# A change to a kernel

A Trainium2 kernel in raw Bass. Each change is traced through the code before it is run; then its result is given, and at the end why.

## The inputs

From the reference program:

~~~python
D_MODEL = 1024
BATCH = 1
SEQ = 256
DEPTH = 2
N_MIXERS = 2
N_REC_LAYERS = (DEPTH + 1) // 2
N_ATT_LAYERS = DEPTH // 2
EPS = 1e-6
D_RNN = D_MODEL
RG_BLOCKS = 4
RG_BW = D_RNN // RG_BLOCKS
CONV_W = 4
RG_C = 8.0
H_ATT = 16
D_QK = 64
D_V = 64
D_LAT = 128
H_IDX = 8
D_IDX = 64
TOPK_MAX = 256
Q_BLOCK = 128
ATT_SCALE = D_QK ** -0.5
IDX_W_SCALE = (H_IDX ** -0.5) * (D_IDX ** -0.5)
ATT_IN_SPLITS = [H_ATT * D_QK,
                 H_ATT * D_QK + D_LAT,
                 H_ATT * D_QK + D_LAT + H_IDX * D_IDX,
                 H_ATT * D_QK + D_LAT + H_IDX * D_IDX + D_IDX]
ATT_IN_DIM = ATT_IN_SPLITS[-1] + H_IDX
NUM_BUCKETS = 32
MAX_DISTANCE = 128
MAX_EXACT = NUM_BUCKETS // 2
D_FF = 4 * D_MODEL
DEPTH_2 = 1
GRID_W = 64
CTX_LEN = 256
D_BRANCH = D_MODEL // 2
NA_HEAD_DIM = 64
NA_HEADS = D_BRANCH // NA_HEAD_DIM
WIN_ROWS = 8
WIN_COLS = 16
Q_COLS = 16
BAND_COLS = min(Q_COLS + WIN_COLS, GRID_W)
SHORT_CONV_W = 3
CONF_CONV_W = 31
N_BRANCH = 3
NEG_INF = -1e30
def setup_inputs(seed=0):
    out = dict(first_inputs(seed))
    for name, value in second_inputs(seed + 1).items():
        if name != "x":
            out[name + "_2"] = value
    return out
def setup_inputs(seed=0):
    import zlib
    import numpy as np
    out = dict(_drawn_inputs(seed))
    spreads = {}
    factors = {'rec_b_a': 8.0,
     'rec_b_x': 8.0,
     'att_kv_norm_g': 7.488,
     'ctx_2': 2.742,
     'q_norm_g_2': 8.0,
     'k_norm_g_2': 8.0,
     'rpb_2': 52.912,
     'conv_conf_b_2': 8.0,
     'ln_conf_g_2': 5.851,
     'ln_conf_b_2': 25.811}
    for name, (base, spread) in spreads.items():
        noise = np.random.default_rng([zlib.crc32(name.encode()), seed]).standard_normal(out[name].shape)
        drawn = base * np.exp(spread * noise) if base else spread * noise
        out[name] = __import__('jax').numpy.asarray(drawn.astype(out[name].dtype))
    for name, factor in factors.items():
        out[name] = (out[name] * factor).astype(out[name].dtype)
    return out
~~~

## The kernel

This version passes the check below. Parts that the changes do not touch are left out, as marked.

~~~python
from contextlib import ExitStack
import numpy as np
import concourse.bass as bass
from concourse import mybir
ADA_AT = [[], [], [0, 1, 2, 3], [4, 5, 6, 7], [8, 9, 10, 11]]
def plan():
    p = []
    p += [("B", "w_ada_2", 0, 256 * j) for j in ADA_AT[0]]
    p += [("B", "rec_w_in", 0, 1024 + 256 * j) for j in range(4)]
    p += [("R", "rec", 0, half) for half in range(2)]
    p += [("B", "rec_w_in", 0, 256 * j) for j in range(4)]
    p += [("D", "rec_w_out", 0, j) for j in range(4)]
    p += [("B", "w_ada_2", 0, 256 * j) for j in ADA_AT[2]]
    for layer in range(2):
# ... lines 15 to 19 left out
        if layer == 0:
            p += [("B", "w_ada_2", 0, 256 * j) for j in ADA_AT[3]]
            p += [("C", "att_w_in", 0, j) for j in (0, 1)]
# ... lines 23 to 26 left out
    p += [("Q", "w_in_2", 4 * i, 512 * c) for c in (1, 2, 0) for i in (0, 1)]
# ... lines 28 to 32 left out
    for br, name in ((1, "w_out_b_2"), (0, "w_out_a_2"), (2, "w_out_c_2")):
        if br == 2:
            p += [("B", "w_in_2", 0, 5120 + 256 * i) for i in (0, 1)]
        for n in (0, 1):
            p.append(("Q", name, 0, 512 * n))
            p += [("B", "w_in_2", 0, 5632 + 1024 * br + 512 * n + 256 * i) for i in (0, 1)]
    p += [("D", "w_o_2", 0, j) for j in range(4)]
    return p
WIDTH = {"B": 2048, "D": 2048, "Q": 2048, "C": 1056, "R": 2048}
COLS = {}
def columns():
# ... lines 44 to 50 stand in the diff
    ):
        out[name] = at
        at += n
    out["end"] = at
    return out
# ... lines 56 to 58 left out
        if isinstance(a, (list, tuple)):
            out += flat(a)
        elif a is not None:
            out.append(a)
    return out
# ... lines 64 to 69 stand in the diff
        self.eng, self.fn, self.after, self.cost, self.dma = eng, fn, flat(after), cost, dma
        self.ways = {eng: (fn, cost)}
        self.first, self.second = eng, None
        if other is not None:
            self.second = other[0]
            self.ways[other[0]] = other[1:]
        self.name, self.prio, self.table = name, prio, table
        self.signals = False
        self.value = 0
class Ring:
    def __init__(self, items):
        self.items, self.n, self.free = list(items), 0, {}
    def take(self):
        i = self.items[self.n % len(self.items)]
        self.n += 1
        return i, self.free.get(i, [])
    def give(self, i, *handles):
        self.free[i] = flat(handles)
# ... lines 88 to 92 left out
class Queues:
# ... lines 94 to 96 left out
    def add(self, eng, fn, after=(), cost=100, dma=None, name="", prio=0, table=None,
            other=None):
        op = Op(eng, fn, after, cost, dma, name, prio + self.bias, table, other)
        self.ops.append(op)
        return op
    def order(self, rounds=8):
        ops = self.ops
        for i, o in enumerate(ops):
# ... lines 105 to 109 left out
        for _ in range(rounds):
# ... lines 111 to 123 left out
    def tails(self, chain):
        state, order = {}, []
        for root in self.ops:
            if root in state:
                continue
            stack = [(root, 0)]
# ... lines 130 to 145 left out
    def pass_(self, chain):
# ... lines 147 to 151 left out
        free = {e: 0.0 for e in queues}
# ... lines 153 to 158 left out
        for _ in range(len(ops)):
# ... lines 160 to 169 left out
            if o.second is not None:
                f2 = max(free[o.second], o.at) + o.ways[o.second][1]
                if f2 + SWAP < t + o.ways[e][1]:
                    o.eng = e = o.second
                    t = max(free[e], o.at)
# ... lines 175 to 180 left out
            if e == "sp":
                free[e] = t + 60
                bus = max(t, bus) + cost
                o.end = bus + 2000
            else:
                free[e] = o.end = t + cost
# ... lines 187 to 193 left out
    def number(self, queues, sems):
# ... lines 195 to 199 left out
        for e, q in queues.items():
            for o in q:
                if o.dma is not None:
                    o.sem = o.dma
                    count[o.dma] = count.get(o.dma, 0) + 16
                    o.value = count[o.dma]
# ... lines 206 to 210 left out
    def write(self, e, engine, queue, sems):
        seen = {}
        for o in queue:
# ... lines 214 to 219 left out
                if seen.get(s, 0) < v:
                    engine.wait_ge(sems[s], v)
                    seen[s] = v
            last = o.fn(engine)
            if o.dma is not None:
# ... lines 225 to 231 stand in the diff
    PLAN = plan()
    Q = Queues()
    NRAW, NW = 3, 4
    base = [(nc.sbuf_base + 63) // 64 * 64]
    def sb(name, shape, dt=F32, at=None):
# ... lines 237 to 243 left out
    RAW = sb("RAW", [128, NRAW, 2048])
    WH = sb("WH", [128, NW, 2048], F32R)
# ... lines 246 to 250 left out
    XBh = sb("XBh", [128, 8, 256], F32R)
    XBl = sb("XBl", [128, 8, 256], F32R)
    CP = sb("CP", [128, C["end"]])
# ... lines 254 to 272 left out
    (SC, AR, ADA, CS, AB), arena = area(arena, [
        ("SC", [128, 8, 128], F32R), ("AR", [128, 256], F32), ("ADA", [128, 24, 2], F32),
        ("CS", [128, 2, 16], F32), ("AB", [128, 2, 8], F32)])
# ... lines 276 to 280 left out
    def cc(name, i=0, n=1):
        return CP[:, C[name] + i:C[name] + i + n]
    def dve(fn, after, n, kind="tt", **k):
        per = {"tt": 1.04, "cp": 0.52, "ts": 0.52, "stt": 1.04}[kind]
        fixed = {"tt": 70, "cp": 70, "ts": 130, "stt": 130}[kind]
        return Q.add("dve", fn, after, fixed + per * n, **k)
    def act(fn, after, n, ptr=False, **k):
        return Q.add("act", fn, after, 60 + 0.85 * n + (93 if ptr else 0), **k)
    def pool(fn, after, n, **k):
        return Q.add("pool", fn, after, 150 + 2.1 * n, **k)
    def pe(fn, after, cost, **k):
        return Q.add("pe", fn, after, cost, **k)
    def dma(dst, src, after, sem, nbytes, **k):
        return Q.add("sp", lambda e: e.dma_start(dst, src), after, nbytes / 360.0, dma=sem, **k)
    dma_sems = []
    def dsem(name):
        dma_sems.append(name)
        return name
    stack = ExitStack()
    PS = [stack.enter_context(nc.psum_tensor(f"ps{i}", [128, 512], F32)) for i in range(8)]
    free = {i: [] for i in range(8)}
    nh = dve(lambda e: e.memset(NH[:, :], -0.5), [], 8)
    ld_x = [dma(X[:, t, :], x[t * 128:(t + 1) * 128, :], [], dsem(f"x{t}"), 1 << 19, prio=1e8 - t * 2e7) for t in range(2)]
    ld_id = dma(CP[:, 0:128], cp[:, 0:128], [], dsem("id"), 1 << 16, prio=0.9e8)
    ld_rest = dma(CP[:, 128:C["end"]], cp[:, 128:C["end"]], [], dsem("cp"), 512 * (C["end"] - 128))
    ld_cp = [ld_id, ld_rest]
    gring = Ring([0, 1])
    gsems = [dsem("g0"), dsem("g1")]
    def load_g(i):
        s, fr = gring.take()
        return s, dma(GB[:, s, :], gb[i], fr, gsems[s], 1 << 19, prio=0 if i else 0.5e8)
    rsems = [dsem(f"raw{i}") for i in range(NRAW)]
# ... lines 313 to 315 left out
    def chunk(kind, name=None, parts=True):
# ... lines 317 to 324 left out
        ld = dma(RAW[:, r, 0:width], src, wring["read"].get(i - NRAW, []), rsems[r], 512 * width, name=f"ld{i}")
# ... lines 326 to 335 left out
        for a in range(2):
            h = width // 2
            sl = slice(a * h, (a + 1) * h)
            hi = act(lambda e, sl=sl: e.copy(WH[:, s, sl], RAW[:, r, sl]), [ld, rel], h, name=f"hi{i}",
# ... lines 340 to 356 left out
        last = None
# ... lines 358 to 376 left out
        last = after
# ... lines 378 to 416 left out
    def copyhl(dst, srcap, src_f, after, n, war=(), psum=False):
        dh, dl = dst
        hi = act(lambda e: e.copy(dh, srcap), [after, war], n,
# ... lines 420 to 425 left out
    def square_sum(src, n, scale, after, out=None):
# ... lines 427 to 444 left out
    def norm_to(xt, g, g_ld, xready, war, kdeps):
        xh, xl = xt
        used = []
        for t in range(2):
            acc, sq = [], []
            for n in range(2):
                a, o = square_sum(X[:, t, n * 512:(n + 1) * 512], 512, 1.0 / 32, [xready[t][n]])
# ... lines 452 to 455 left out
            for n in range(2):
                sl = slice(n * 512, (n + 1) * 512)
                o = dve(lambda e, sl=sl, t=t, r=r: e.scalar_tensor_tensor(
                    out=XN[:, t, sl], in0=X[:, t, sl], scalar=r, in1=GB[:, g, sl], op0=ALU.mult, op1=ALU.mult),
                    [p, g_ld, xready[t][n], xnfree[t]], 512, "stt")
# ... lines 461 to 471 left out
    def residual(last):
        out = [[None, None], [None, None]]
        for t in range(2):
            for n in range(2):
                b = 2 * t + n
                o = dve(lambda e, t=t, n=n, b=b: e.tensor_tensor(
                    X[:, t, n * 512:(n + 1) * 512], PS[b][:, :], X[:, t, n * 512:(n + 1) * 512], ALU.add),
                    [last[b]], 512)
                free[b] = [o]
                out[t][n] = o
        return out
    XA, XB = (XAh, XAl), (XBh, XBl)
    def kd():
        return {k: [] for k in range(8)}
    def finish(handles):
        so = dsem("out")
        for t in range(2):
            dma(out[t * 128:(t + 1) * 128, :], X[:, t, :], handles, so, 1 << 19, name="out")
    bring = {"r": Ring([0, 1, 2, 3, 4, 5, 6, 7])}
    def put(b, *handles):
        free[b] = flat(handles)
        if b > 5:
            tring.give(b, handles)
    def take():
        b, _ = bring["r"].take()
        return b, free[b] if b < 6 else tring.free.get(b, [])
    zsc = dve(lambda e: e.memset(SC[:, :, :].bitcast(F32), 0.0), [], 1024)
    CV = CP[:, C["c"]:C["c"] + 16]
    TH = CS[:, 0, :]
    SV = CS[:, 1, :]
    a1 = act(lambda e: e.activation(TH, CV, AF.Tanh, scale=0.5), [ld_cp], 16, table="exp")
    a2 = dve(lambda e: e.scalar_tensor_tensor(out=SV, in0=TH, scalar=1.0, in1=CV, op0=ALU.add, op1=ALU.mult), [a1], 16)
    a2 = dve(lambda e: e.tensor_scalar(SV, SV, 0.5, None, ALU.mult), [a2], 16)
    sc_ready = []
    for wch in range(2):
        s = SV[:, 8 * wch:8 * wch + 8]
        hi = act(lambda e, s=s, wch=wch: e.copy(SC[:, :, 2 * wch], s), [a2, zsc], 8)
        lo = dve(lambda e, s=s, wch=wch: e.tensor_tensor(SC[:, :, 2 * wch + 1], s, SC[:, :, 2 * wch].bitcast(F32), ALU.subtract),
                 [hi, zsc], 8)
# ... lines 511 to 517 stand in the diff
        o = None
        for half in range(2):
            def fn(e, half=half):
                for k in range(4 * half, 4 * half + 4):
                    h, l = passes(c, k * 256, 256)
                    e.matmul(PS[b][:, 0:256], SC[:, k, :], h, start=k == 0, stop=False)
                    last = e.matmul(PS[b][:, 0:256], SC[:, k, :], l, start=False, stop=k == 7)
# ... lines 525 to 542 stand in the diff
    (XR, XC, RT, IT, STn, AT), _ = area(arena, [
        ("XR", [128, 8, 260], F32), ("XC", [128, 8, 256], F32),
        ("RT", [128, 4, 512], F32), ("IT", [128, 4, 512], F32), ("STn", [128, 4, 512], F32),
        ("AT", [128, 4, 512], F32)])
    LM = stat(16 * 5)
# ... lines 548 to 553 left out
    o1 = small(lambda e: e.tensor_scalar(NL, cc("lam", 0, 8), -1.0, None, ALU.mult), ld_cp)
    o2 = small(lambda e: e.tensor_tensor(AL, NL, cc("lam", 0, 8), ALU.max), o1)
    o3 = act(lambda e: e.activation(EX, AL, AF.Exp, scale=-1.0), [o2], 8, table="exp")
    o4 = small(lambda e: e.tensor_scalar(DN, EX, 2.0, None, ALU.add), o3)
# ... lines 558 to 560 left out
    o8 = small(lambda e: e.tensor_scalar(PO, Z2, 1.0 / 17, 1.0 / 15, ALU.mult, ALU.add), o7)
    for d in (13, 11, 9, 7, 5, 3, 1):
        o8 = small(lambda e: e.tensor_tensor(PO, PO, Z2, ALU.mult), o8)
        o8 = small(lambda e, d=d: e.tensor_scalar(PO, PO, 1.0 / d, None, ALU.add), o8)
# ... lines 565 to 567 left out
    o11 = small(lambda e: e.tensor_tensor(SP, SP, PO, ALU.add), o9, o10)
# ... lines 569 to 575 left out
    def xr_chunk(j):
        c = chunk("B", "rec_w_in")
        b, fr = take()
        last = bchunk(c, XA, b, kda, fr)
        release(c, last)
        use_a.append(last)
        ev = act(lambda e: e.copy(XR[:, 2 * j:2 * j + 2, 3:259], PS[b][:, :].rearrange("p (c s) -> p c s", c=2)),
                 [last], 512, name="xr")
        put(b, ev)
        for ch in (2 * j, 2 * j + 1):
            o = act(lambda e, ch=ch: e.activation(XC[:, ch, :], XR[:, ch, 0:256], AF.Identity, scale=cc("cw", ch), bias=cc("cb", ch)),
                    [ev, zero, ld_cp], 256, True)
            for k in range(1, 4):
                o = dve(lambda e, ch=ch, k=k: e.scalar_tensor_tensor(
                    out=XC[:, ch, :], in0=XR[:, ch, k:k + 256], scalar=cc("cw", 8 * k + ch), in1=XC[:, ch, :],
                    op0=ALU.mult, op1=ALU.add), [o, ev], 256, "stt")
# ... lines 592 to 597 left out
    for half in range(2):
        c = chunk("R", parts=False)
        rel = []
        for bi in range(2):
            blk = 2 * half + bi
            ri_use[blk] = []
            for which in range(2):
# ... lines 605 to 617 left out
                sig[blk, which] = [act(lambda e, b=b, m=m, dst=dst, bn=bn, blk=blk: e.activation(
                    dst[:, blk, m * 256:(m + 1) * 256], PS[b][:, m * 256:(m + 1) * 256], AF.Sigmoid,
                    bias=cc(bn, 2 * blk + m)), [last, c8_ready, ld_cp], 256, True, table="sig", name="sig") for m in range(2)]
                put(b, sig[blk, which])
# ... lines 622 to 635 left out
    for blk in range(4):
        q = act(lambda e, blk=blk: e.activation(RT[:, blk, :], AT[:, blk, :], AF.Square), [ex[blk], sig[blk, 2]], 512)
        v = dve(lambda e, blk=blk: e.scalar_tensor_tensor(
            out=STn[:, blk, :], in0=RT[:, blk, :], scalar=1.0, in1=STn[:, blk, :], op0=ALU.add, op1=ALU.mult), [q], 512, "stt")
# ... lines 640 to 642 left out
        scans[blk] = [dve(lambda e, blk=blk, m=m: e.tensor_tensor_scan(
            XR[:, 2 * blk + m, 0:256], AT[:, blk, m * 256:(m + 1) * 256], IT[:, blk, m * 256:(m + 1) * 256], 0.0,
            ALU.mult, ALU.add), [u, ex[blk]], 256) for m in range(2)]
    rec_end = []
    for j in range(4):
        c = chunk("B", "rec_w_in")
        b, fr = take()
        last = bchunk(c, XA, b, kda, fr)
# ... lines 651 to 655 left out
        put(b, o)
        y = dve(lambda e, sl=sl: e.tensor_tensor(XC[:, sl, :], XR[:, sl, 0:256], XC[:, sl, :], ALU.mult), [scans[j], o], 512)
        hl = copyhl((XBh[:, sl, :], XBl[:, sl, :]), XC[:, sl, :], XC[:, sl, :], [y], 512)
        kdy[2 * j] = kdy[2 * j + 1] = hl
        rec_end.append(hl)
    bring["r"] = Ring([0, 1, 2, 3, 4, 5])
    g1 = load_g(1)
    last = {}
    dchunks([chunk("D", "rec_w_out"), chunk("D", "rec_w_out")], [0, 2], XB, kdy, True, False, last, False)
# ... lines 665 to 673 stand in the diff
        (HTh, HTl, RL, SQ), end = area(arena, [
            (f"HTh{layer}", [128, 3, 512], F32R), (f"HTl{layer}", [128, 3, 512], F32R),
            (f"RL{layer}", [128, 2, 512], F32), (f"SQ{layer}", [128, 2, 512], F32)])
        ring = Ring([0, 1, 2])
        ring.free = {i: arena_war for i in range(3)}
        tr = Ring([0, 1])
        tr.free = {i: arena_war for i in range(2)}
        ub = Ring([4, 5])
        use = []
        last = {}
        held = []
        def up(j):
            c = chunk("B", "mlp_w_up")
            b, _ = ub.take()
            o = bchunk(c, XA, b, kda, free[b])
# ... lines 689 to 693 left out
            free[b] = [r]
# ... lines 695 to 700 left out
        def down(js, hs, first, lastone):
            cs = [chunk("D", "mlp_w_down") for _ in js]
# ... lines 703 to 706 left out
            else:
                use2 = {c.i: [] for c in cs}
                for t in range(2):
                    for n in range(2):
                        b = 2 * t + n
                        for q, c in enumerate(cs):
# ... lines 713 to 722 left out
            if during is not None:
                during(j, end, arena_war)
        down([14, 15], held[14:16], False, True)
        return last, use
    for j in ADA_AT[2]:
# ... lines 728 to 736 stand in the diff
    g2 = load_g(2)
    kda = kd()
    norm_to(XA, g2[0], g2[1], xready, use_a2, kda)
    (QT, QI, KI, CT, CN, UK, UV, KC, SCO, RLh, MS, BI, BM, LG, PT, QL, OL), _ = area(arena, [
        ("QT", [128, 8, 256], F32), ("QI", [128, 4, 256], F32), ("KI", [128, 256], F32), ("CT", [128, 256], F32),
# ... lines 742 to 746 left out
    ld_uk = dma(UK[:, :], uk, ar, dsem("uk"), 1 << 19)
    ld_uv = dma(UV[:, :], uv, ar, dsem("uv"), 1 << 19)
    cs = [chunk("C"), chunk("C")]
    rel = []
    kc = []
    for t in range(2):
        b, fr = take()
        items = [(cs[k // 4], (k % 4) // 2, (k % 4) * 264, k) for k in range(8)]
        o = aform(items, XA, t, b, 264, kda, [fr], True, True)
        rel.append(o)
        ev = act(lambda e, b=b, t=t: e.copy(KC[:, t, :], PS[b][:, 0:264]), [o, ar], 264)
        put(b, ev)
# ... lines 759 to 763 left out
    for t in range(2):
        acc, sq = square_sum(KC[:, t, 128:256], 128, 1.0, [kc[t]])
        r, p = rstd([acc], 1.0 / 128, [sq])
        o = dve(lambda e, t=t, r=r: e.scalar_tensor_tensor(
            out=CN[:, t, :], in0=KC[:, t, 128:256], scalar=r, in1=cc("gkv", 0, 128), op0=ALU.mult, op1=ALU.mult),
# ... lines 769 to 771 left out
        def two(e, b=b, t=t):
            e.transpose(PS[b][:, 0:128], KC[:, t, 0:128], cc("id", 0, 128))
            return e.transpose(PS[b][:, 128:256], CN[:, t, :], cc("id", 0, 128))
        tr = pe(two, [kc[t], o, fr], 220, name="tr")
        e1 = act(lambda e, b=b, t=t: e.copy(KI[:, t * 128:(t + 1) * 128], PS[b][:, 0:128]), [tr, ar], 128)
        e2 = act(lambda e, b=b, t=t: e.copy(CT[:, t * 128:(t + 1) * 128], PS[b][:, 128:256]), [tr, ar], 128)
# ... lines 778 to 780 left out
        wi.append((wt, dve(lambda e, wt=wt, t=t: e.tensor_scalar(wt, KC[:, t, 256:264], (8 ** -0.5) * (64 ** -0.5), None, ALU.mult),
                           [kc[t]], 8)))
    def proj(dst, j):
        c = chunk("B", "att_w_in")
        b, fr = take()
        o = bchunk(c, XA, b, kda, fr)
        release(c, o)
        use_d.append(o)
        ev = act(lambda e: e.copy(dst[:, 2 * j:2 * j + 2, :], PS[b][:, :].rearrange("p (m q) -> p m q", m=2)), [o, ar], 512)
# ... lines 790 to 822 left out
        o = dve(lambda e, a1=a1: e.tensor_tensor(SCO[:, a1 - 128:a1], SCO[:, a1 - 128:a1], cc("cmask", 0, 128), ALU.add),
                [sprev[t], ld_cp], 128)
# ... lines 825 to 832 left out
    bisems = [dsem(f"bi{i}") for i in range(4)]
# ... lines 834 to 839 left out
    def head(h):
        m, hp = h // 2, 64 * (h % 2)
        i, fr = biring.take()
        ld = dma(BI[:, i, :], dbias[h], [fr, ar], bisems[i], 1 << 17)
# ... lines 844 to 867 left out
        for t, (a0, a1) in enumerate(spans):
            nm = stat()
            v = dve(lambda e, a0=a0, a1=a1, nm=nm: e.tensor_tensor_reduce(
                LG[:, g, a0:a1], PS[b2][:, a0:a1], BM[:, j, a0:a1], -1.0, 3e38, ALU.add, ALU.min, nm),
# ... lines 872 to 876 left out
        put(b2, adds)
        bmring.give(j, adds)
        rr = dve(lambda e: e.reciprocal(rc, sums), exs, 2)
        for t, (a0, a1) in enumerate(spans):
            norm.append(dve(lambda e, a0=a0, a1=a1, t=t: e.tensor_scalar(
                LG[:, g, a0:a1], LG[:, g, a0:a1], rc[:, t:t + 1], None, ALU.mult), [rr], a1 - a0, "ts"))
        tb, fr = tring.take()
        def trp(e):
            for n in range(3):
                last = e.transpose(PS[tb][:, n * 128:(n + 1) * 128], LG[:, g, n * 128:(n + 1) * 128], cc("id", 0, 128))
# ... lines 887 to 890 left out
        ev = act(lambda e: e.copy(PT[:, pt, :], PS[tb][:, 0:384]), [tr, fr, ar], 384)
# ... lines 892 to 896 left out
        o = pe(pv, [ev, cn, free[b3]], 650)
        ptring.give(pt, o)
        ol, fr = olring.take()
        oe = act(lambda e: e.copy(OL[:, ol, :], PS[b3][:, 0:256]), [o, fr, ar], 256)
        put(b3, oe)
        if h % 4 == 0:
            bo = otring.take()[0]
            ot["b"], ot["free"], ot["os"] = bo, free[bo], []
        bo = ot["b"]
        col = 256 * ((h % 4) // 2)
        o = pe(lambda e: e.matmul(PS[bo][hp:hp + 64, col:col + 256], UV[:, h * 64:(h + 1) * 64], OL[:, ol, :], start=True, stop=True),
               [oe, ld_uv, ot["free"]], 432)
        olring.give(ol, o)
        ot["os"].append(o)
        if h % 4 == 3:
            k = h // 4 * 2
            src = PS[bo][:, :].rearrange("p (k q) -> p k q", k=2)
            hl = copyhl((XBh[:, k:k + 2, :], XBl[:, k:k + 2, :]), src, src, ot["os"], 512, war_xb, True)
            put(bo, hl)
# ... lines 916 to 919 left out
    att_end = heads[-4:]
    g3 = load_g(3)
    last = {}
    dchunks([chunk("D", "att_w_o"), chunk("D", "att_w_o")], [0, 2], XB, kdo, True, False, last, False)
# ... lines 924 to 932 stand in the diff
        out=AB[:, wch, :], in0=ADA[:, 8:16, wch], scalar=1.0, in1=cc("g2", 0, 8), op0=ALU.add, op1=ALU.mult),
        [ada_done[j] for j in range(8)], 8) for wch in range(2)]
    shift_ready = [ada_done[j] for j in range(4)]
    kdc = kd()
    def modulated(xt, t, n, tr, b, wch, war, tile, tile_free, kdeps):
        xh, xl = xt
        es = []
        for q4 in range(4):
            k = 4 * n + q4
            es.append(act(lambda e, q4=q4, k=k: e.activation(
                tile[:, q4 * 128:(q4 + 1) * 128], PS[b][:, q4 * 128:(q4 + 1) * 128], AF.Identity,
                bias=ADA[:, k, wch:wch + 1], scale=AB[:, wch, k:k + 1]), [tr, ab, shift_ready, tile_free], 128, True))
# ... lines 945 to 947 left out
        hi = dve(lambda e: e.tensor_copy(dh, src), [es, war], 512, "cp")
        lo = dve(lambda e: e.tensor_tensor(dl, src, dh.bitcast(F32), ALU.subtract), [hi, war], 512)
        for k in range(4 * n, 4 * n + 4):
            kdeps[k].append([hi, lo])
        return [hi, lo]
    tile_ring = Ring([0, 1])
    ctx_end = []
    def during(j, end, war):
# ... lines 956 to 958 left out
        Q.bias = CB
        (CX, TB), _ = area(end, [("CX%d" % t, [128, 1024], F32), ("TB%d" % t, [128, 2, 512], F32)])
        ld = dma(CX[:, :], ctx[t * 128:(t + 1) * 128, :], [war, ctx_end], dsem(f"ctx{t}"), 1 << 19)
# ... lines 962 to 967 left out
        for n in range(2):
# ... lines 969 to 972 left out
            o = modulated(XB, t, n, tr, b, 1, use_b, TB[:, i, :], [fr, war], kdc)
            tile_ring.give(i, o)
            ctx_end.append([o, tr])
        Q.bias = 0
# ... lines 977 to 985 stand in the diff
        ("TT", [128, 3, 512], F32), ("NB", [128, 2, 512], F32)])
    (QQ, KT, VV, LG2, P2), _ = area(at, [
        ("QQ", [128, 4, 256], F32), ("KT", [128, 4, 512], F32), ("VV", [128, 4, 512], F32),
        ("LG2", [128, 2, 512], F32), ("P2", [128, 4, 256], F32)])
    (GT, MAC, MTh, MTl), _ = area(at, [
# ... lines 991 to 993 left out
    ttring.free = {i: flat(ar) for i in range(3)}
    kda = kd()
    x1 = [None, None]
    for t in range(2):
        acc, sq = [], []
        for n in range(2):
            a, o = square_sum(X[:, t, n * 512:(n + 1) * 512], 512, 1.0 / 32, [xready[t][n]])
# ... lines 1001 to 1004 left out
        for n in range(2):
            sl = slice(n * 512, (n + 1) * 512)
            o = dve(lambda e, sl=sl, t=t, r=r: e.scalar_tensor_tensor(
                out=X[:, t, sl], in0=X[:, t, sl], scalar=r, in1=GB[:, g4[0], sl], op0=ALU.mult, op1=ALU.mult),
                [p, g4[1], xready[t]], 512, "stt")
# ... lines 1010 to 1013 left out
        x1[t] = used
        r, p = rstd(acc, None, sq)
        trs = []
        for n in range(2):
            sl = slice(n * 512, (n + 1) * 512)
            v = dve(lambda e, sl=sl, t=t, r=r: e.tensor_scalar(XN[:, t, sl], X[:, t, sl], r, None, ALU.mult),
                    [p, used, xnfree[t]], 512, "ts")
            b, tr = transposes(XN[:, t, sl], [v])
            trs.append(tr)
            i, fr = ttring.take()
            o = modulated(XA, t, n, tr, b, 0, use_a3, TT[:, i, :], fr, kda)
# ... lines 1025 to 1043 stand in the diff
    kt_done, vv_done, qq_done = [], {}, []
    def tokens(cs, xt, kdeps, t):
        b, fr = take()
        items = [(cs[k // 4], (k % 4) // 2, (k % 4) * 512, k) for k in range(8)]
        return b, aform(items, xt, t, b, 512, kdeps, [fr], True, True)
    def headnorm(b, o, dst, gcol, g_ready):
# ... lines 1050 to 1053 left out
        v = dve(lambda e: e.tensor_reduce(ss, tl.rearrange("p (h d) -> p h d", h=8), AX.X, ALU.add), [sq], 512)
        v2 = dve(lambda e: e.tensor_scalar(ss, ss, 1.0 / 64, 1e-6, ALU.mult, ALU.add), [v], 8)
# ... lines 1056 to 1058 left out
        put(b, v)
# ... lines 1060 to 1065 left out
    def value(b, o, s):
        e1 = act(lambda e: e.copy(VV[:, s, :], PS[b][:, :]), [o, ar], 512)
        put(b, e1)
        vv_done[s] = e1
    ck = [chunk("Q", "w_in_2"), chunk("Q", "w_in_2")]
    cv = [chunk("Q", "w_in_2"), chunk("Q", "w_in_2")]
    rk, rv = [], []
    for xt, kdeps, base_s in ((XB, kdc, 2), (XA, kda, 0)):
        for t in range(2):
# ... lines 1075 to 1077 left out
            kt_done.append(headnorm(b, o, KT[:, :, s * 128:(s + 1) * 128], cc("kg"), ld_cp))
# ... lines 1079 to 1088 left out
    cq = [chunk("Q", "w_in_2"), chunk("Q", "w_in_2")]
    rq = []
    for t in range(2):
        b, o = tokens(cq, XA, kda, t)
        rq.append(o)
        qq_done.append(headnorm(b, o, QQ[:, :, t * 128:(t + 1) * 128], qg, qg_ready))
# ... lines 1095 to 1102 left out
    YB, YC = [(XBh[:, 4 * z:4 * z + 4, :], XBl[:, 4 * z:4 * z + 4, :]) for z in range(2)]
# ... lines 1104 to 1150 left out
    nbsem = [dsem("nb0"), dsem("nb1")]
    zpad = [dve(lambda e, i=i: e.memset(NB[:, i, 256:512], 0.0), [ar], 256) for i in range(2)]
    nbring = Ring([0, 1])
    nbring.free = {0: flat(ar), 1: flat(ar)}
# ... lines 1155 to 1157 left out
    lring.free = {0: flat(ar), 1: flat(ar)}
    abring = Ring([4, 5])
    yaf = {"b": None}
    ya_done = {}
    def nahead(h):
        m, hp = h // 2, 64 * (h % 2)
        evs = []
        for t in range(2):
            nb, fr = nbring.take()
            ld = dma(NB[:, nb, 0:256], nbias[h, t], [fr], nbsem[nb], 1 << 17)
# ... lines 1168 to 1226 left out
    yb_done, yc_done = {}, {}
# ... lines 1228 to 1238 left out
        yb_done[j] = hl
        return hl
    def conformer():
        cz = []
        for j in range(2):
            b, o = zchunk()
            gate_use.append(o)
            cz.append(silu2(b, o, two(AZ, j), [ya_done[2 * j], ya_done[2 * j + 1]]))
        b, fr = take()
        def mean(e):
            for c4 in range(4):
                last = e.matmul(PS[b][:, 0:256], cc("ones", 0, 128), UU[:, c4, :], start=c4 == 0, stop=c4 == 3)
            return last
        o = pe(mean, [[conv_u[c4] for c4 in range(4)], fr, ld_cp], 1728)
# ... lines 1253 to 1258 left out
        def var(e):
            for t in range(2):
                for c4 in range(4):
                    at = (c4 % 2) * 256 + t * 128
                    last = e.matmul(PS[b][:, 256 + 2 * t:258 + 2 * t], CV2[:, c4 // 2, at:at + 128], cc("ones", 0, 2),
# ... lines 1264 to 1267 left out
        v = dve(lambda e: e.tensor_scalar(ve, PS[b][:, 256:260].rearrange("p (t o) -> p t o", o=2)[:, :, 0], 1e-6, None, ALU.add), [o2], 2)
        p = pool(lambda e: e.tensor_tensor(rs, ve, NH[:, 0:2], ALU.pow), [v, nh], 2, name="pow")
        dg = [dve(lambda e, t=t: e.tensor_scalar(CV2[:, 0, t * 128:(t + 1) * 128], cc("id", 0, 128), rs[:, t:t + 1], 512.0,
                                                 ALU.mult, ALU.mult), [p], 128, "ts") for t in range(2)]
        lnv = []
        o3 = pe(lambda e: e.matmul(PS[b][:, 256:512], cc("ones", 0, 128), CV2[:, 0, 0:256], start=True, stop=True), [dg], 432)
        for j in range(2):
# ... lines 1275 to 1278 left out
            put(b, lnv)
            ns = [dve(lambda e, ch=ch: e.tensor_scalar(UU[:, ch, :], UU[:, ch, :], cc("lg", ch), cc("lb", ch), ALU.mult, ALU.add),
# ... lines 1281 to 1283 left out
            v = dve(lambda e, j=j, i=i: e.scalar_tensor_tensor(out=two(UU, j), in0=TT[:, i, :], scalar=1.0, in1=two(UU, j),
                                                               op0=ALU.add, op1=ALU.mult), [a], 512, "stt")
            ttring.give(i, v)
            v = dve(lambda e, j=j: e.scalar_tensor_tensor(out=two(UU, j), in0=two(UU, j), scalar=0.25, in1=two(AZ, j),
                                                          op0=ALU.mult, op1=ALU.mult), [v, cz[j]], 512, "stt")
            yc_done[j] = copyhl((two(YC[0], j), two(YC[1], j)), two(UU, j), two(UU, j), [v], 512, ctx_used)
# ... lines 1290 to 1293 left out
    nahead(2)
    shortgate(0)
    nahead(3)
    yb_last = shortgate(1)
# ... lines 1298 to 1320 stand in the diff
    mt_done = kd()
    def branch(br, name, ys, ydone, first, lastone):
        yh, yl = ys
        for n in range(2):
            c = chunk("Q", name)
            rel = []
            for i2 in range(2):
# ... lines 1328 to 1337 left out
                put(bg, th)
                q = 2 * n + i2
                if first:
                    v = dve(lambda e, i=i, b=b, q=q: e.scalar_tensor_tensor(
                        out=two(MAC, q), in0=TT[:, i, :], scalar=1.0, in1=PS[b][:, :], op0=ALU.add, op1=ALU.mult),
                        [th, last, mac_over], 512, "stt")
                    put(b, v)
                else:
                    v = dve(lambda e, i=i, b=b: e.scalar_tensor_tensor(
                        out=TT[:, i, :], in0=TT[:, i, :], scalar=1.0, in1=PS[b][:, :], op0=ALU.add, op1=ALU.mult),
                        [th, last], 512, "stt")
                    put(b, v)
                    v = dve(lambda e, i=i, q=q: e.tensor_tensor(two(MAC, q), two(MAC, q), TT[:, i, :], ALU.add), [v, mac[q]], 512)
# ... lines 1351 to 1359 left out
    branch(1, "w_out_b_2", YB, yb_done, True, False)
    branch(0, "w_out_a_2", (YAh, YAl), ya_done, False, False)
    conformer()
    branch(2, "w_out_c_2", YC, yc_done, False, True)
    gt = []
    for n in range(2):
        i, fr = ttring.take()
        dg = [dve(lambda e, q4=q4, i=i, n=n: e.tensor_scalar(
            TT[:, i, q4 * 128:(q4 + 1) * 128], cc("id", 0, 128), ADA[:, 16 + 4 * n + q4, 0:1], None, ALU.mult),
            [fr, ld_cp, [ada_done[j] for j in range(8, 12)]], 128, "ts") for q4 in range(4)]
        b, fr = take()
        o = pe(lambda e, i=i, b=b: e.matmul(PS[b][:, :], cc("ones", 0, 128), TT[:, i, :], start=True, stop=True), [dg, fr], 858)
# ... lines 1372 to 1375 left out
    last = {}
    dchunks([chunk("D", "w_o_2"), chunk("D", "w_o_2")], [0, 2], (MTh, MTl), mt_done, True, False, last, False)
    dchunks([chunk("D", "w_o_2"), chunk("D", "w_o_2")], [4, 6], (MTh, MTl), mt_done, False, True, last, True)
    so = dsem("out")
# ... lines 1380 to 1388 left out
    return run(nc, Q, stack, dma_sems)
def run(nc, Q, stack, dma_sems):
    queues = Q.order()
    sems = {n: stack.enter_context(nc.semaphore(f"s_{n}")) for n in ["pe", "act", "dve", "pool"] + dma_sems}
    Q.number(queues, sems)
    with nc.Block() as block:
        @block.sync
        def _(e):
            Q.write("sp", e, queues["sp"], sems)
            e.wait_ge(sems["out"], Q.count["out"])
        @block.tensor
        def _(e):
            Q.write("pe", e, queues["pe"], sems)
        @block.scalar
        def _(e):
            Q.write("act", e, queues["act"], sems)
        @block.vector
        def _(e):
            Q.write("dve", e, queues["dve"], sems)
        @block.gpsimd
        def _(e):
            Q.write("pool", e, queues["pool"], sems)
    stack.close()
    return Q
def host_weights(i):
    parts = []
    for kind, name, layer, a in plan():
# ... lines 1416 to 1419 left out
        elif kind == "Q":
# ... lines 1421 to 1425 left out
        elif kind == "C":
            v = i[name][0][a * 512:(a + 1) * 512]
            m = np.concatenate([v[:, 1664:1728], v[:, 1664:1728], v[:, 1024:1152], v[:, 1728:1736]], 1).reshape(4, 128, 264)
        else:
            m = np.stack([i[n][0][2 * a + b][kk * 128:(kk + 1) * 128] for b in range(2) for n in ("rec_w_a", "rec_w_x")
                          for kk in range(2)])
        parts.append(np.ascontiguousarray(m.transpose(1, 0, 2)).reshape(-1))
    return np.concatenate(parts)
def host_constants(i):
    C = columns()
    cp = np.zeros((128, C["end"]), np.float32)
    def put(name, v):
        cp[:v.shape[0], C[name]:C[name] + v.shape[1]] = v
    def cols(v):
        return v.reshape(-1, 128).T
    put("id", np.eye(128, dtype=np.float32))
    q, s = np.arange(128)[:, None], np.arange(128)[None]
# ... lines 1443 to 1449 stand in the diff
    for n, k in (("cb", "rec_conv_b"), ("ba", "rec_b_a"), ("bx", "rec_b_x"), ("lam", "rec_lambda"), ("fb", "conv_conf_b_2"),
                 ("lg", "ln_conf_g_2"), ("lb", "ln_conf_b_2"), ("c", "c_2")):
        put(n, cols(i[k][0]))
    put("cctx", cols(i["c_ctx_2"]))
    for n, k in (("qg", "q_norm_g_2"), ("kg", "k_norm_g_2")):
        put(n, np.concatenate([i[k][0], i[k][0]])[:, None])
    put("sw", np.concatenate([cols(v) for v in i["conv_short_w_2"][0]], 1))
    put("fw", np.concatenate([cols(v) for v in i["conv_conf_w_2"][0]], 1))
    return cp
def t5_buckets(n):
    import math
    n = np.maximum(n, 0)
    large = 16 + (np.log(np.maximum(n, 1).astype(np.float32) / np.float32(16)) / np.float32(math.log(8)) * np.float32(16)).astype(np.int32)
    return np.where(n < 16, n, np.minimum(large, 31))
def host_biases(i):
    q, s = np.arange(128)[:, None], np.arange(256)[None]
    d = 128 + q - s
    db = np.where((d >= 0)[None], i["rel_bias"][t5_buckets(d)].transpose(2, 0, 1), np.float32(-1e30)).astype(np.float32)
    qq, kk = np.arange(256)[:, None], np.arange(256)[None]
    r, qc, kr, kc = qq // 64, qq % 64, kk // 64, kk % 64
    c0 = np.clip(qc - 8, 0, 48)
    ok = (kc >= c0) & (kc < c0 + 16)
    dr, dc = kr - r + 7, np.clip(kc - qc, -15, 15) + 15
    nb = np.where(ok[None], i["rpb_2"][0][:, dr, dc], np.float32(-1e30)).astype(np.float32)
    return np.ascontiguousarray(db), np.ascontiguousarray(nb.reshape(8, 2, 128, 256))
def arrays_of(i):
    i = {k: np.asarray(v) for k, v in i.items()}
    db, nb = host_biases(i)
    g = np.concatenate([i["norm_mix_g"][0:1], i["norm_mlp_g"][0:1], i["norm_mix_g"][1:2], i["norm_mlp_g"][1:2],
                        i["final_norm_g"][None]])
    return {
        "w": host_weights(i), "x": i["x"][0], "ctx": i["ctx_2"][0], "cp": host_constants(i),
        "gb": np.ascontiguousarray(np.repeat(g[:, None], 128, 1)), "dbias": db, "nbias": nb,
        "uk": np.ascontiguousarray(i["att_w_uk"][0].reshape(8, 128, 128).transpose(1, 0, 2)).reshape(128, 1024),
        "uv": np.ascontiguousarray(i["att_w_uv"][0].transpose(1, 0, 2)).reshape(128, 1024),
    }
def kernel(**inputs):
# ... lines 1487 to 1491 left out
    for name, a in arrays_of(inputs).items():
        a = np.ascontiguousarray(a)
        arrays[f"in_{name}_dram"] = a
        args[name] = nc.dram_tensor(f"in_{name}_dram", a.shape, _mybir.dt.from_np(a.dtype), kind="ExternalInput").ap()
    o = nc.dram_tensor("out_0_dram", (256, 1024), _mybir.dt.float32, kind="ExternalOutput").ap()
    build(nc, out=o, **args)
    r = _run(nc, [arrays], core_ids=[0])
    return r.results[0]["out_0_dram"].reshape(1, 256, 1024)
~~~

## The check

Each version is built for the chip and then run in the instruction-level simulator with its race detector on. The run must end, and the outputs must be finite and agree with the reference within bounds. A version can fail by a data race, a semaphore race, a deadlock, NaN or inf, wrong values, a read of memory that it has not written, or a refusal by the build. The simulator fills memory that was never written with NaN and refuses most reads of bytes that still belong to an earlier tile.

## Change 1, to the kernel above

~~~diff
--- before.py
+++ after.py
@@ -44,7 +44,7 @@
     at = 0
     out = {}
     for name, n in (
-        ("id", 128), ("cmask", 128), ("ones", 128), ("gkv", 128), ("sel", 2),
+        ("id", 128), ("cmask", 128), ("ones", 128), ("gkv", 128), ("sel", 8),
         ("g2", 8), ("bada", 48), ("cw", 32), ("cb", 8), ("ba", 8), ("bx", 8), ("lam", 8),
         ("qg", 1), ("kg", 1), ("sw", 12), ("fw", 124), ("fb", 4), ("lg", 4), ("lb", 4),
         ("c", 8), ("cctx", 8),
@@ -64,6 +64,7 @@
 CHAINED = ("pe",)
 PW = 0
 CB = 20000
+WARM = 22
 SWAP = 1e9
 class Op:
     def __init__(self, eng, fn, after, cost, dma, name, prio, table, other):
@@ -225,7 +226,7 @@
                 last.then_inc(sems[o.dma], 16)
             elif o.signals:
                 last.then_inc(sems[e], 1)
-def build(nc: bass.Bass, w, x, ctx, cp, gb, dbias, nbias, uk, uv, out, stop=None, dbg=0):
+def build(nc: bass.Bass, w, x, ctx, cp, gb, dbias, nbias, uk, uv, out):
     F32, F32R = mybir.dt.float32, mybir.dt.float32r
     ALU, AF, AX = mybir.AluOpType, mybir.ActivationFunctionType, mybir.AxisListType
     C = columns()
@@ -511,7 +512,8 @@
         sc_ready += [hi, lo]
     aring = Ring([4, 5])
     ada_done = {}
-    arl = [[]]
+    arl = [[], [], []]
+    zar = dve(lambda e: e.memset(AR[:, :], 0.0), [], 256)
     def ada(j):
         c = chunk("B", "w_ada_2")
         b, _ = aring.take()
@@ -525,18 +527,28 @@
                 return last
             o = pe(fn, [c.ready[half], free[b], sc_ready, o], 8 * 109, name="ada")
         release(c, o)
-        r = act(lambda e: e.copy(AR[0:4, :], PS[b][0:4, 0:256]), [o, arl[0]], 256)
+        g, q = j // 4, j % 4
+        arl[g].append(act(lambda e: e.copy(AR[32 * q:32 * q + 4, :], PS[b][0:4, 0:256]), [o, zar, arl[g - 1] if g else None], 256))
+        free[b] = [arl[g][-1]]
+        if q < 3:
+            return
         def cols(e):
             for m in range(2):
-                last = e.matmul(PS[b][:, 256 + 2 * m:258 + 2 * m], AR[0:4, m * 128:(m + 1) * 128],
-                                CP[0:4, C["sel"]:C["sel"] + 2], start=True, stop=True)
+                last = e.matmul(PS[b][:, 256 + 8 * m:264 + 8 * m], AR[:, m * 128:(m + 1) * 128], cc("sel", 0, 8), start=True, stop=True)
             return last
-        p = pe(cols, [r], 430)
-        arl[0] = [p]
+        p = pe(cols, [arl[g], ld_cp], 430, name="cols")
+        arl[g] = [p]
         v = dve(lambda e: e.tensor_tensor(
-            ADA[:, 2 * j:2 * j + 2, :].rearrange("p a b -> p (a b)"), PS[b][:, 256:260], cc("bada", 4 * j, 4), ALU.add), [p], 4)
+            ADA[:, 8 * g:8 * g + 8, :].rearrange("p (q m) w -> p m q w", m=2),
+            PS[b][:, 256:272].rearrange("p (m q w) -> p m q w", m=2, w=2),
+            cc("bada", 16 * g, 16).rearrange("p (q m w) -> p m q w", m=2, w=2), ALU.add), [p], 16)
         free[b] = [v]
-        ada_done[j] = v
+        for k in range(4):
+            ada_done[4 * g + k] = v
+    for _ in range(WARM):
+        o = pe(lambda e: e.matmul(PS[5][:, :], SC[:, 0, :], SC[:, 0:4, :].rearrange("p a b -> p (a b)"), start=True, stop=True),
+           [zsc], 430, name="warm", prio=-1e7)
+        free[5] = [o]
     g0 = load_g(0)
     kda = kd()
     norm_to(XA, g0[0], g0[1], [[o, o] for o in ld_x], [], kda)
@@ -665,9 +677,6 @@
     dchunks([chunk("D", "rec_w_out"), chunk("D", "rec_w_out")], [4, 6], XB, kdy, False, True, last, True)
     use_b = [last[b] for b in range(4)]
     xready = residual(last)
-    if stop == "rec":
-        finish(xready)
-        return run(nc, Q, stack, dma_sems)
     def mlp(layer, xready, g, xt_war, arena_war, during=None):
         kda = kd()
         norm_to(XA, g[0], g[1], xready, xt_war, kda)
@@ -728,9 +737,6 @@
         ada(j)
     last, use_a2 = mlp(0, xready, g1, use_a, [rec_end], None)
     xready = residual(last)
-    if stop == "mlp0":
-        finish(xready)
-        return run(nc, Q, stack, dma_sems)
     mlp_end = [last[b] for b in range(4)]
     for j in ADA_AT[3]:
         ada(j)
@@ -924,9 +930,6 @@
     dchunks([chunk("D", "att_w_o"), chunk("D", "att_w_o")], [4, 6], XB, kdo, False, True, last, True)
     use_b = [last[b] for b in range(4)]
     xready = residual(last)
-    if stop == "dsa":
-        finish(xready)
-        return run(nc, Q, stack, dma_sems)
     for j in ADA_AT[4]:
         ada(j)
     ab = [dve(lambda e, wch=wch: e.scalar_tensor_tensor(
@@ -977,9 +980,6 @@
     last, use_a3 = mlp(1, xready, g3, use_d, [att_end], during)
     g4 = load_g(4)
     xready = residual(last)
-    if stop == "mlp1":
-        finish([xready, ctx_end])
-        return run(nc, Q, stack, dma_sems)
     mlp_end = [[last[b] for b in range(4)], ctx_end]
     (YAh, YAl, AZ, TT, NB), at = area(arena, [
         ("YAh", [128, 4, 256], F32R), ("YAl", [128, 4, 256], F32R), ("AZ", [128, 4, 256], F32),
@@ -1025,19 +1025,6 @@
             ttring.give(i, o)
         xnfree[t] = trs
     x1 = [x1, xnfree[0], xnfree[1]]
-    if stop == "hc":
-        so = dsem("out")
-        dma(out[0:128, :].rearrange("p (c s) -> p c s", c=4), XBh[:, 0:4, :].bitcast(F32), [kdc[k] for k in range(8)], so, 1 << 18)
-        dma(out[128:256, :].rearrange("p (c s) -> p c s", c=4), XBh[:, 4:8, :].bitcast(F32), [kdc[k] for k in range(8)], so, 1 << 18)
-        return run(nc, Q, stack, dma_sems)
-    if stop == "hA":
-        so = dsem("out")
-        dma(out[0:128, 0:48], ADA[:, :, :].rearrange("p a b -> p (a b)"), [kdc[k] for k in range(8)]+[kda[0]], so, 1 << 18)
-        dma(out[0:128, 48:64], AB[:, :, :].rearrange("p a b -> p (a b)"), [kdc[k] for k in range(8)], so, 1 << 18)
-        return run(nc, Q, stack, dma_sems)
-    if stop == "x1":
-        finish([x1, kda[0], kda[7]])
-        return run(nc, Q, stack, dma_sems)
     bring["r"] = Ring([0, 1, 2, 3])
     qg = stat()
     qg_ready = dve(lambda e: e.tensor_scalar(qg, cc("qg"), 0.125, None, ALU.mult), [ld_cp], 1)
@@ -1298,23 +1285,6 @@
     (CV2,), _ = area(tmp, [("CV2", [128, 2, 512], F32)])
     for h in (4, 5, 6, 7):
         nahead(h)
-    if stop == "br":
-        so = dsem("out")
-        h = [ya_done[m] for m in range(4)] + [yb_done[j] for j in range(2)] + [yc_done[j] for j in range(2)]
-        for n, ap in enumerate((YAh[:, :, :], YAl[:, :, :], YB[0], YB[1], YC[0], YC[1])):
-            rr = 128 * (n % 2)
-            if n // 2 == dbg:
-                dma(out[rr:rr + 128, :].rearrange("p (c s) -> p c s", c=4), ap.bitcast(F32), h, so, 1 << 18)
-        if dbg == 3:
-            for n in range(2):
-                dma(out[128 * n:128 * n + 128, :].rearrange("p (c s) -> p c s", c=2), KT[:, 2 * n:2 * n + 2, :], h, so, 1 << 18)
-        if dbg == 4:
-            for n in range(2):
-                dma(out[128 * n:128 * n + 128, :].rearrange("p (c s) -> p c s", c=2), VV[:, 2 * n:2 * n + 2, :], h, so, 1 << 18)
-        if dbg == 5:
-            dma(out[0:128, :].rearrange("p (c s) -> p c s", c=4), QQ[:, :, :], h, so, 1 << 18)
-            dma(out[128:256, :].rearrange("p (c s) -> p c s", c=4), AZ[:, :, :], h, so, 1 << 18)
-        return run(nc, Q, stack, dma_sems)
     mac_over, mt_over, gt_over = logit_ops, pv_ops, logit_ops
     gate_use = []
     mac = {}
@@ -1443,7 +1413,11 @@
     put("cmask", np.where(s <= q, 0, -1e30).astype(np.float32))
     put("ones", np.full((128, 128), 1 / 512, np.float32))
     put("gkv", np.repeat(i["att_kv_norm_g"], 128, 0))
-    put("sel", np.array([[1, 0], [1, 0], [0, 1], [0, 1]], np.float32))
+    sel = np.zeros((128, 8), np.float32)
+    for r in range(4):
+        for k in range(4):
+            sel[32 * r + k, 2 * r + k // 2] = 1
+    put("sel", sel)
     put("g2", cols(i["norm_g_2"][0]))
     put("bada", np.repeat(cols(i["b_ada_2"][0]), 2, 1))
     put("cw", np.concatenate([cols(v) for v in i["rec_conv_w"][0]], 1))
~~~

### Trace

1. The diff, in order.
- `columns`: `sel` goes from 2 to 8 columns, so later CP offsets move by 6.
- `WARM = 22` is added, and `build` loses `stop` and `dbg`.
- `ada`: `arl` becomes three lists, `zar` zeroes AR, copies go to AR rows 32q to 32q+3, and one `cols` and one add serve four chunks.
- 22 warm matmuls read SC and write PS[5].
- Seven `if stop == ...` blocks go.
- `host_constants`: `sel` becomes [128, 8].

2. Removed blocks. Each ran only for a given `stop` and ended in `return run(...)`. The call is `build(nc, out=o, **args)`, with `stop` None, so none of them added an op or a wait. The surviving `so = dsem("out")` near the end is unchanged.

3. CP and `sel`. `put("sel", sel)` writes 128 rows by 8 columns, exactly the width in `columns`. `ld_rest` loads `CP[:, 128:C["end"]]`, and `end` follows from the same table. CP grows by 24 bytes per partition; the SBUF total cannot be formed from the printed lines. All readers index through `C[...]`, so the shift is consistent.

4. AR writes. For j=0, g=0, q=0 the copy reads `PS[b][0:4, 0:256]` and writes `AR[0:4]`; j=1 writes 32:36, j=3 writes 96:100. All starts are quadrant starts. The Trainium skill's held-instruction model treats input and output start quadrants as separate quantities, which fits a shifted output. Each copy waits on `zar`, so the memset comes first.
   For j=4, g=1, the copy also waits on `arl[0]`, which by then is `[p]`, the first `cols`. Does it catch an unfinished list? Chunks 0 to 3 all sit in `ADA_AT[2]`, so `arl[0] = [p]` is set before j=4 is traced, and `flat(after)` copies handles at creation. The same holds at j=8 with `arl[1]`.

5. PSUM banks in `ada`. `aring` gives 4, 5, 4, 5 for j=0..3. At j=2 the matmuls wait `free[4]`, the copy of j=0. At j=3 bank 5 waits the copy of j=1. `cols` of j=3 writes bank 5 columns 256 to 271 after `arl[g]`, which includes the copy that last read that bank; then `free[b] = [v]`. No engine meets another in one bank. Both `cols` matmuls use `start=True`; the second clears bits but not data, and neither adds to earlier data.

6. Arithmetic of `cols`. K is 128 rows of AR, M is 128, N is 8. Row 32q+k feeds column 2q + k//2, so the high and low rows of one condition add together. Rows not written by a copy are zero in AR by `zar` and zero in `sel`, so no NaN enters. For m=1, q=2, w=1 the PSUM column is 256+8+4+1 = 269, and the view `(m q w)` reads 256 + 8m + 2q + w = 269. The target is ADA row 8g+2q+m = 8g+5. The old code for j = 4g+2 wrote row 2j+m = 8g+5: equal. The bias is column 16g+4q+2m+w = 16g+11; the old one is 4j+2m+w = 16g+8+3: equal.
   Is the add's pattern legal? The free dims are m, q, w, three of them; the skill describes tensor-tensor as three 3-D patterns, and only one input is in PSUM.

7. Consumers. `ada_done[4 * g + k] = v` fills four keys at q=3. `shift_ready`, `ab` and `gt` read keys 0–3, 0–7 and 8–11 after all three loops, so no key is missing. `cols` gained `ld_cp`, so `sel` is loaded before it is read, and `v` follows `p`, which covers `bada`.

8. Warm matmuls, operands. `SC[:, 0, :]` is [128, 128] and the moving operand is [128, 512], both F32R; the output fills one bank. `zsc` writes all of SC before the first. The lambda captures no loop variable. `free[5] = [o]` is set, so the next user of bank 5 waits the last one, and nobody reads the result.

9. Warm matmuls against SC writers. Before them the code traces `SC[:, :, 2 * wch]` copies on ScalarE and the low parts on VectorE, after `[a2, zsc]` only. The warm ops read `SC[:, 0:4, :]` and wait only on `[zsc]`. No direct edge joins the two. Is there an order through the queues?
   `hi` follows a2, a1 and `ld_cp`, hence `ld_rest`. By the cost model, ahead of it on the bus are x0 (1456 ns), id (182), x1 (1456) and g0 (1456), about 4.55 us. The first raw chunk, 1 MiB or 2.9 us, feeds the head of the PE chain, so `ld_rest` plausibly follows it and perhaps two more. With one raw chunk ahead it lands near 10.4 us; with three, near 16.3 us.
   The warm ops can start near 1.1 us, and 22 x 430 is 9.5 us, so they fill the time until raw0, landed near 9.5 us, is split for the first `bchunk`. ScalarE later evacuates PE results: the `xr` copy after `last` waits on a PE count that covers all PE ops queued earlier, and matmuls complete in program order according to the skill. If that copy precedes `hi` on the ScalarE queue, the warm reads come before the SC writes. The low part waits on `hi`.

10. How firm is that? The selection lines of `pass_` and `order` are left out, so the queue positions are not proven. With `ld_rest` after three raw chunks the order holds through the `xr` copy. With `ld_rest` after one, some late warm ops could share time with `hi`. `prio=-1e7` only defers warm ops when other PE work is ready, and little is ready before about 7 us. The values are harmless, since no one reads the warm result.

11. Weighing. The regrouped `ada` is consistent in rows, columns and waits, and the removed blocks were dead. The one exposure is the warm read of SC against the `hi` and `lo` writes; a data race there is possible but depends on the schedule. The late `ld_cp` behind a1, together with the ScalarE waits on PE results, is likely to order it. The forecast is a pass, with a data race as the main alternative; the line that closes it is `a1 = act(..., [ld_cp], 16, table="exp")`.

Verdict before the run: it passes the check (chance of passing: 63 in 100).

### Result

The version failed with a data race.

~~~text
RaceCondition: Single-core race (core 0)
WRITE(SC_63) without proper synchronization with prior op READ(SC_63) which is PE instruction #38, but this WRITE is only synchronized with PE instructions through #35.
Prior Instruction I-688 :  PE Matmult out=[dt.float32@ps5_set:[[512, 128], [1, 512]]] in=[dt.float32r@SC_63_set:[[1024, 128], [1, 512]], dt.float32r@SC_63_set:[[1024, 128], [1, 128]]] start_tensor_calc=True stop_tensor_calc=True tile_size=(128, 128) tile_position=(0, 0) 
Current Instruction I-7033 : ACT TensorCopy wait:S[s_dve]>=25 out=[dt.float32r@SC_63_set:[[1024, 128], [128, 8]]] in=[dt.float32@CS_66_set+16:[[32, 128], [1, 8]]]  update:S[s_act]++1
~~~

## Trying a fix

Step 9 found it: PE #38 is a warm matmul reading SC, while the ACT copy `hi` waits only `s_dve>=25`, and its PE knowledge ends at #35. `hi` needs every warm op as predecessor; `free[5]` needs the full list too, since one handle need not be the last queued.

~~~diff
--- before.py
+++ after.py
@@ -504,8 +504,11 @@
     a2 = dve(lambda e: e.scalar_tensor_tensor(out=SV, in0=TH, scalar=1.0, in1=CV, op0=ALU.add, op1=ALU.mult), [a1], 16)
     a2 = dve(lambda e: e.tensor_scalar(SV, SV, 0.5, None, ALU.mult), [a2], 16)
+    warm = [pe(lambda e: e.matmul(PS[5][:, :], SC[:, 0, :], SC[:, 0:4, :].rearrange("p a b -> p (a b)"), start=True, stop=True),
+               [zsc], 430, name="warm", prio=-1e7) for _ in range(WARM)]
+    free[5] = warm
     sc_ready = []
     for wch in range(2):
         s = SV[:, 8 * wch:8 * wch + 8]
-        hi = act(lambda e, s=s, wch=wch: e.copy(SC[:, :, 2 * wch], s), [a2, zsc], 8)
+        hi = act(lambda e, s=s, wch=wch: e.copy(SC[:, :, 2 * wch], s), [a2, zsc, warm], 8)
         lo = dve(lambda e, s=s, wch=wch: e.tensor_tensor(SC[:, :, 2 * wch + 1], s, SC[:, :, 2 * wch].bitcast(F32), ALU.subtract),
                  [hi, zsc], 8)
@@ -546,8 +549,4 @@
         for k in range(4):
             ada_done[4 * g + k] = v
-    for _ in range(WARM):
-        o = pe(lambda e: e.matmul(PS[5][:, :], SC[:, 0, :], SC[:, 0:4, :].rearrange("p a b -> p (a b)"), start=True, stop=True),
-           [zsc], 430, name="warm", prio=-1e7)
-        free[5] = [o]
     g0 = load_g(0)
     kda = kd()
~~~

Both `hi` copies now follow all 22 warm reads, and each `lo` follows its `hi`, so no SC write can overlap them. Users of bank 5 wait for every warm write. Warm ops depend only on `zsc`, so no cycle arises and no space is added. The remaining risk is that the new edges move queue positions and expose another missing edge; that seems less likely than a pass. Chance of passing: 82 in 100.

The patched version passed the check.

The pass confirms that the wait lists cure the race between the warm reads and the SC writes; the patched version was not run on a chip. It gives up the overlap of `hi` with the warm matmuls and keeps the rest of the change. The remark that "one handle need not be the last queued" guesses at left-out scheduler lines, and no run tested the `free[5]` part alone.

## Why change 1 failed

The deciding rule comes from the code and the message: a writer on another engine must be ordered after every earlier reader by a wait, direct or through other operations, and a schedule that merely tends that way does not count. Before the change the printed PE readers of SC were the `ada` matmuls, which wait on `sc_ready`.

On a chip the reported pair should do no harm: the read feeds a PS[5] result that no printed line reads, and the later `ada` groups begin with `start=k == 0`. That is not run.

The trace in hindsight. Step 9 found the pair and then replaced the missing edge with arrival times. With one raw chunk ahead its own figures give almost no margin: a start near 1.1 us plus 22 x 430 ns ends near 10.6 us, after its 10.4 us for `ld_rest`. `prio=-1e7` can push the warm ops later still.

Step 11 names `[ld_cp]` on `a1` as the closing line. That waits for a DMA and orders nothing against PE. The `xr` copy it leaned on is no dependency of `hi`.

Step 8 says that with `free[5] = [o]` the next user of bank 5 waits "the last one". That is the last traced; the failing loop does not chain the 22, so their issue order rests on the scheduler. The patched version leaves them unchained but puts all 22 in `free[5]` and in the list of `hi`. Step 10's remark that the values are harmless holds for the reported pair but does not satisfy the race detector.

Two slips had no part in the failure: step 1 counts seven removed `stop` blocks where the diff removes eight, and step 4 supports the shifted AR copy with the skill's model of Vector instructions although that copy runs on ScalarE.

To carry over. When warm-up matmuls read a buffer that other engines fill later, check that each later writer is ordered after every warm matmul, for example by waiting on all of them, on the last of a chain, or on an operation that itself follows them all; estimated times and low priority are not an order.
